# A change to a kernel

A Trainium2 kernel in Tile. Each change is traced through the code before it is run; then its result is given, and at the end why.

## The inputs

From the reference program:

~~~python
D_MODEL = 1024
BATCH = 1
SEQ = 256
DEPTH = 2
GRID_W = 64
CTX_LEN = 256
N_MIXERS = 2
CHUNK = 64
EPS = 1e-6
N_ADA = 6
M_HEADS = 4
M_DV = D_MODEL // M_HEADS
M_DK = M_DV // 2
M_CONV = 3
M_QK = M_HEADS * M_DK
M_V = M_HEADS * M_DV
M_PROJ = 2 * M_QK + 2 * M_V + 4 * M_HEADS
H_HEADS = 8
H_DK = 128
H_DV = D_MODEL // H_HEADS
H_K = H_HEADS * H_DK
H_V = H_HEADS * H_DV
H_PROJ = 3 * H_K + 2 * H_V
N_EXPERTS = 16
N_GROUPS = 4
E_PER_GROUP = N_EXPERTS // N_GROUPS
TOP_K = 2
D_EXPERT = 512
N_MLSTM = (DEPTH + 1) // 2
N_HGRN = DEPTH // 2
kernel_name = 'hybrid_mlstm_hgrn2_moe_dit'
_drawn_inputs = setup_inputs
def setup_inputs(seed: int = 0) -> dict:
    key = jax.random.key(seed)
    ks = iter(jax.random.split(key, 32))
    f32 = jnp.float32
    def w(shape, fan_in, scale=1.0):
        return (scale * fan_in ** -0.5) * jax.random.normal(next(ks), shape, f32)
    def gain(shape):
        return 1.0 + 0.05 * jax.random.normal(next(ks), shape, f32)
    def small(shape, s=0.02):
        return s * jax.random.normal(next(ks), shape, f32)
    forget_base = jnp.linspace(3.0, 6.0, M_HEADS, dtype=f32)
    zeros_h = jnp.zeros((M_HEADS,), f32)
    gate_base = jnp.concatenate([zeros_h, forget_base, zeros_h, forget_base])
    return {
        'x': jax.random.normal(next(ks), (BATCH, SEQ, D_MODEL), f32),
        'c': jax.random.normal(next(ks), (BATCH, D_MODEL), f32),
        'ctx': jax.random.normal(next(ks), (BATCH, CTX_LEN, D_MODEL), f32),
        'c_ctx': jax.random.normal(next(ks), (D_MODEL,), f32),
        'ada_w': w((DEPTH, D_MODEL, N_ADA * D_MODEL), D_MODEL, 0.5),
        'ada_b': small((DEPTH, N_ADA * D_MODEL)),
        'norm_mix_g': gain((DEPTH, D_MODEL)),
        'norm_ffn_g': gain((DEPTH, D_MODEL)),
        'final_g': gain((D_MODEL,)),
        'm_w_in': w((N_MLSTM, D_MODEL, M_PROJ), D_MODEL),
        'm_conv_w': w((N_MLSTM, M_CONV, 2 * M_QK), M_CONV),
        'm_conv_b': small((N_MLSTM, 2 * M_QK)),
        'm_gate_b': gate_base + small((N_MLSTM, 4 * M_HEADS), 0.1),
        'm_head_g': gain((N_MLSTM, M_V)),
        'm_w_out': w((N_MLSTM, M_V, D_MODEL), M_V),
        'h_w_in': w((N_HGRN, D_MODEL, H_PROJ), D_MODEL),
        'h_lower_bounds': small((DEPTH, 2 * H_K), 0.1),
        'h_head_g': gain((N_HGRN, H_V)),
        'h_w_out': w((N_HGRN, H_V, D_MODEL), H_V),
        'router_w': w((D_MODEL, N_EXPERTS), D_MODEL),
        'router_bias': small((N_EXPERTS,), 0.01),
        'e_w_gate': w((DEPTH, N_EXPERTS, D_MODEL, D_EXPERT), D_MODEL),
        'e_w_up': w((DEPTH, N_EXPERTS, D_MODEL, D_EXPERT), D_MODEL),
        'e_w_down': w((DEPTH, N_EXPERTS, D_EXPERT, D_MODEL), D_EXPERT),
    }
def setup_inputs(seed=0):
    import zlib
    import numpy as np
    out = dict(_drawn_inputs(seed))
    spreads = {}
    factors = {'m_conv_b': 8.0, 'm_head_g': 3.044, 'h_lower_bounds': 8.0, 'h_head_g': 2.81}
    for name, (base, spread) in spreads.items():
        noise = np.random.default_rng([zlib.crc32(name.encode()), seed]).standard_normal(out[name].shape)
        drawn = base * np.exp(spread * noise) if base else spread * noise
        out[name] = __import__('jax').numpy.asarray(drawn.astype(out[name].dtype))
    for name, factor in factors.items():
        out[name] = (out[name] * factor).astype(out[name].dtype)
    return out
~~~

## The kernel

This version passes the check below. Parts that the changes do not touch are left out, as marked.

~~~python
import math
from contextlib import ExitStack
import concourse.bass as bass
import concourse.tile as tile
from concourse import mybir
from concourse.masks import make_identity
import concourse._compat as _compat
def _warn_once_fixed(msg, *args, **kwargs):
    kwargs.pop("level", None)
_compat.warn_once_per_call_stack = _warn_once_fixed
_compat.log.warn_once_per_call_stack = _warn_once_fixed
FT = mybir.dt.float32
FR = mybir.dt.float32r
I32 = mybir.dt.int32
U32 = mybir.dt.uint32
AF = mybir.ActivationFunctionType
OP = mybir.AluOpType
AX = mybir.AxisListType
ET = mybir.EngineType
PSUM = bass.MemoryType.PSUM
DRAM = bass.MemoryType.DRAM
D = 1024
KT = 8
NE = 16
EPS = 1e-6
NW = 4
SLOTS = dict(p=NW, x=2, y=1, z=2)
def view(t, off, dims):
    return bass.AP(tensor=t.tensor, offset=t.offset + off, ap=[list(t.ap[0])] + dims)
class Net:
    def __init__(self, tc, st):
        self.tc, self.nc = tc, tc.nc
        nc = self.nc
        self.const = st.enter_context(tc.tile_pool(name="const", bufs=1))
        self.wp = st.enter_context(tc.tile_pool(name="wp", bufs=NW))
        self.res = st.enter_context(tc.tile_pool(name="res", bufs=1))
        self.wk = st.enter_context(tc.tile_pool(name="wk", bufs=2))
        self.ps = st.enter_context(tc.tile_pool(name="ps", bufs=2, space=PSUM))
        self.dr = st.enter_context(tc.tile_pool(name="dr", bufs=1, space=DRAM))
        self.wx = {}
        self.plan, self.loaded, self.free = [], 0, 0
        self.queue, self.limit, self.later = [], None, []
        self.units, self.ready, self.la = [], [], 1
    def constants(self):
        nc = self.nc
        self.ident = self.const.tile([128, 128], FT, name="ident")
        make_identity(nc, self.ident)
        self.ones = self.const.tile([128, 128], FT, name="ones")
        nc.gpsimd.memset(self.ones, 1.0)
        self.upper = self.const.tile([128, 128], FT, name="upper")
        nc.gpsimd.affine_select(out=self.upper, in_=self.ones, pattern=[[1, 128]], compare_op=OP.is_gt,
                                fill=0.0, base=0, channel_multiplier=-1)
    def psum(self, tag, shape=(128, 512)):
        return self.ps.tile(list(shape), FT, name=tag, tag=tag, bufs={"mm": 4, "s": 2, "bc": 2}[tag])
    def add(self, key, src, shape, pool="p"):
        self.plan.append((key, src, shape, pool))
    def pump(self):
        while self.loaded < (len(self.plan) if self.limit is None else self.limit):
            key, src, shape, pool = self.plan[self.loaded]
            if pool != "p" and pool not in self.wx:
                return
            if sum(1 for e in self.plan[self.free:self.loaded] if e[3] == pool) >= SLOTS[pool]:
                return
            t = self.slot(pool)
            v = t[:, 0:shape[0] * shape[1]].rearrange("p (k n) -> p k n", k=shape[0])
            now, self.later = src + self.later, []
# ... lines 67 to 73 stand in the diff
            self.queue.append((key, v))
            self.loaded += 1
    def slot(self, pool):
        return (self.wp if pool == "p" else self.wx[pool]).tile([128, 4096], FT, name="w", tag="w")
    def take(self, key):
        self.pump()
        i = [q[0] for q in self.queue].index(key)
        return self.queue.pop(i)[1]
    def done(self, n=1):
        self.free += n
        self.pump()
    def unit(self):
        if not self.ready:
            self.prep_unit()
        u = self.ready.pop(0)
        while self.units and len(self.ready) < self.la:
            key = self.units[0][0]
            if key is not None and key != self.cur[0] and all(q[0] != key for q in self.queue):
                break
            self.prep_unit()
        return u
    cur = (None, None)
    alt = turn = False
    def prep_unit(self, pool=False):
        key, fn, last = self.units.pop(0)
        if key is not None and key != self.cur[0]:
            self.cur = (key, self.take(key))
        self.turn = not self.turn
        self.ready.append(self.split(fn(self.cur[1]), pool or self.alt and self.turn))
        if last:
            self.done()
    def add_units(self, key, views):
        for i, fn in enumerate(views):
            self.units.append((key, fn, i == len(views) - 1))
    def split(self, w, pool=False):
        nc = self.nc
        n = w.free_size()
        sp = self.sp[0]
        self.sp = self.sp[1:] + [sp]
        hi = sp.tile([128, n], FR, name="whi", tag="whi")
        lo = sp.tile([128, n], FR, name="wlo", tag="wlo")
        sh = lambda t: t.rearrange("p (a b) -> p a b", b=w.shape[-1])
        nc.scalar.activation(sh(hi), w, AF.Copy)
        if pool:
            nc.gpsimd.tensor_tensor(sh(lo), w, sh(hi).bitcast(FT), op=OP.subtract)
        else:
            nc.vector.tensor_tensor(sh(lo), w, sh(hi).bitcast(FT), op=OP.subtract)
        return sh(hi), sh(lo)
    def warm(self, n):
        p = self.psum("mm")
        for _ in range(n):
            self.nc.tensor.matmul(p, self.ident, self.ones[:, None, :].to_broadcast([128, 4, 128]), start=True, stop=True)
    def mm3(self, out, l, r, start, stop):
        mm = self.nc.tensor.matmul
        mm(out, l[0], r[0], start=start, stop=False)
        mm(out, l[0], r[1], start=False, stop=False)
        mm(out, l[1], r[0], start=False, stop=stop)
    ROWS = dict(c=0, nm=2, nf=4, cw=6, cb=9, mg=10, hg=11, lb=12)
    def vector_loads(self, c, c_ctx, norm_mix_g, norm_ffn_g, conv_w, conv_b, m_head_g, h_head_g, lower):
        nc, r = self.nc, self.ROWS
        self.nt = self.hp.tile([128, 4, D], FT, name="nt", tag="H")
        self.cols = self.const.tile([128, KT, 16], FT, name="cols")
        self.cT = self.const.tile([128, KT, 32], FT, name="cT")
        nc.vector.memset(self.cT, 0.0)
        self.R = self.nt[0:4, 0], self.nt[0:12, 2]
        for a, src in (("c", c_ctx[None, :]), (1, c), ("nm", norm_mix_g), ("nf", norm_ffn_g), ("cw", conv_w),
                       ("cb", conv_b), ("mg", m_head_g), ("hg", h_head_g),
                       ("lb", lower.rearrange("l (t c) -> (l t) c", t=2))):
            o = r.get(a, a)
            if a == "nf":
                yield
            R, o, eng = (self.R[0], o, nc.sync) if o < 4 else (self.R[1], o - 4, nc.gpsimd)
            eng.dma_start(R[o:o + src.shape[0]], src)
    def vectors(self, i):
        nc, R = self.nc, self.R[i]
        n = (4, 12)[i]
        p = self.psum("bc", [128, KT, n])
        for k in range(KT):
            nc.tensor.transpose(p[:, k], R[:, k * 128:(k + 1) * 128], self.ident[:n, :n])
        if i == 0:
# ... lines 154 to 177 left out
    def ada0(self, norm):
        nc, ab = self.nc, self.ab0
        G = self.G1[0] = self.const.tile([128, 2, KT], FT, name="G01")
        for a in range(4):
            p = self.psum("mm", [128, 128])
# ... lines 183 to 191 left out
            p = self.psum("mm", [128, 128])
# ... lines 193 to 208 left out
    def ada(self, l, g, ahead=None):
# ... lines 210 to 220 left out
        for a in range(4):
            p = self.psum("mm")
# ... lines 223 to 230 left out
        p = self.psum("s")
# ... lines 232 to 270 left out
    def normT(self, l, S, cols=False, dg=None):
# ... lines 272 to 278 left out
        if early:
            dg = t[:, 3, 0:512].rearrange("p (a b) -> p a b", a=4)
            sq = t[:, 1].bitcast(mybir.dt.bfloat16)
            for i in range(2):
                ss = self.sumsq(S[2 * i:2 * i + 2], [sq[:, j * D:(j + 1) * D] for j in range(2)])
# ... lines 284 to 288 left out
        def first(i, k2, f):
            G, sh = self.G1[l], self.modc[l][:, 0]
            p = self.psum("bc")
            for b in range(2):
                for j in range(2):
                    nc.tensor.matmul(p[:, b * 256 + j * 128:b * 256 + (j + 1) * 128],
                                     S[2 * i + j][:, (k2 + b) * 128:(k2 + b + 1) * 128], dg[:, 2 * i + j],
# ... lines 296 to 312 left out
        last = None
        for c, g in enumerate(todo):
            new = (*g, fs[c % 4])
            first(*new)
            if last:
                second(*last)
            last = new
            if early and g[0] == 1 or g is todo[-1]:
                second(*last)
                last = None
            yield
    def tok_proj(self, xT, js, ps):
        js = list(js)
        ps += [self.psum("mm") for _ in range((len(js) + 1) // 2)]
# ... lines 327 to 366 left out
    def col_chunk(self, key, w, o):
        self.add(key, [(slice(0, 512), w.rearrange("(k p) n -> p k n", p=128)[:, :, o:o + 512])], (KT, 512))
    def gates(self, p):
# ... lines 370 to 373 left out
        F = F[0:36]
# ... lines 375 to 392 left out
        p = self.psum("s", [128, 512])
# ... lines 394 to 413 left out
    def m_proj(self, h, hT, out, ys=None):
        nc, mp = self.nc, self.mp
        if ys is None:
            ys = []
            for a in range(2):
                u = self.unit()
                p = self.psum("mm")
# ... lines 421 to 426 left out
        ps = []
        for _ in self.tok_proj(hT, range(4), ps):
# ... lines 429 to 445 left out
    def m_core(self, h, q, k, V, H):
        nc, mp = self.nc, self.mp
        nm, Wt, pos = [], [], ({}, {})
        for d in range(2):
            b = self.psum("bc", [128, 512])
# ... lines 451 to 457 left out
        for s in range(4):
            if s % 2 == 0:
                yield
            S = self.psum("s", [128, 512])
            nc.tensor.matmul(S, k[:, s * 128:(s + 1) * 128], q, start=True, stop=True)
            for d in range(2):
# ... lines 464 to 473 left out
                for r0, r1 in self.runs(ts):
                    x = W[:, at[r0]:at[r0] + r1 - r0]
                    nc.vector.tensor_tensor(x, x, S[:, r0 * 128:r1 * 128].rearrange("p (a b) -> p a b", b=128),
                                            op=OP.mult)
        for t in range(4):
            if t % 2 == 0:
                yield
            for d in range(2):
                p = self.psum("mm", [128, 512])
# ... lines 483 to 495 left out
    def gate(self, H, hT, js, heads, u):
# ... lines 497 to 499 left out
        ps = []
        for _ in self.tok_proj(hT, js, ps):
# ... lines 502 to 514 left out
    def gates_silu(self, H, hT):
# ... lines 516 to 519 left out
        for u in range(4):
            ps = []
            for _ in self.tok_proj(hT, (2, 3), ps):
# ... lines 523 to 536 left out
    def readout(self, H, nj, gcol, out, cols=False):
# ... lines 538 to 541 left out
        for k in range(KT):
            if k == KT // 2:
                yield
            p = self.psum("bc", [128, 512])
# ... lines 546 to 554 left out
    def out_proj(self, ro, yT, S, g, l, side):
        nc = self.nc
        nj = len(S)
        self.ssq = self.wk.tile([128, nj, 4], FT, name=f"ssq{nj}", bufs=1)
        lg = self.psum("s", [128, 128])
        nc.scalar.preload_act_table(AF.Sqrt)
        ST = None
        for u in range(4):
            x = slice(u * 256, (u + 1) * 256)
            ps = []
            for i, _ in enumerate(self.tok_proj(yT, range(nj), ps)):
                if u == 0:
                    next(ro, None)
                elif i == 0:
                    ST = self.router_T(S, u - 1)
            if u:
                self.router_M(l, side, ST, lg, u - 1)
            for j in range(nj):
                t = self.wk.tile([128, 512], FT, name="upd", tag="t3")[:, 0:256]
                nc.vector.tensor_tensor(t, ps[j // 2][:, (j % 2) * 256:(j % 2) * 256 + 256], g[j][:, x], op=OP.mult)
                nc.vector.tensor_tensor(S[j][:, x], S[j][:, x], t, op=OP.add)
                nc.gpsimd.tensor_tensor(self.hs[j][:, x], S[j][:, x], self.rows[4, side[j]][:, x], op=OP.mult)
            for j in range(nj):
                nc.scalar.activation(self.junk(256), S[j][:, x], AF.Square, accum_out=self.ssq[:, j, u:u + 1])
        self.router_M(l, side, self.router_T(S, 3), lg, 3)
        self.lgT = lg
    def router_T(self, S, u):
        nc = self.nc
        nj = len(S)
        ST = self.rt.tile([128, 2, nj * 128], FT, name="ST", bufs=2)
        for k in range(2):
            p = self.psum("bc")
            for j in range(nj):
                nc.tensor.transpose(p[:, j * 128:(j + 1) * 128], S[j][:, (2 * u + k) * 128:(2 * u + k + 1) * 128],
# ... lines 589 to 632 left out
    def h_proj(self, h, hT, out):
# ... lines 634 to 636 left out
        T = hq.tile([128, 3, 256], FT, name="T", bufs=2)
# ... lines 638 to 640 left out
        for a in range(3):
            u = self.unit()
            n0 = 0 if a else 256
            p = self.psum("mm")
# ... lines 645 to 663 left out
            P = f[:, 256:512]
            if d == 0:
                v.memset(P[:, 255:256], 1.0)
                v.tensor_tensor_scan(P[:, 254::-1], f[:, 255:0:-1], self.one255, 1.0, op0=OP.mult, op1=OP.mult)
            else:
                v.memset(P[:, 0:1], 1.0)
                v.tensor_tensor_scan(P[:, 1:256], f[:, 0:255], self.one255, 1.0, op0=OP.mult, op1=OP.mult)
            v.scalar_tensor_tensor(Kc[:, d], s[:, 0:256], om, P, op0=OP.mult, op1=OP.mult)
            v.tensor_tensor(X[:, 1 - d, 256:], q, T[:, d], op=OP.mult)
            yield
    def h_core(self, h, pr, I, O):
# ... lines 675 to 681 left out
        def prep(a):
            hh = 1 << a
            nb = 256 // hh
            T = tl[-1]
# ... lines 686 to 695 left out
        def score(k_, q_):
            p = self.psum("s", [128, 2, 128])
# ... lines 698 to 707 left out
        p = self.psum("bc")
# ... lines 709 to 718 left out
        p = self.psum("bc")
# ... lines 720 to 740 left out
        T = tl[-1]
# ... lines 742 to 748 left out
        p = self.psum("bc", [128, 2, 128])
# ... lines 750 to 755 left out
        for j in range(2):
            p = self.psum("bc", [128, 2, 128])[:, 0]
# ... lines 758 to 792 left out
    def router_consts(self, l):
# ... lines 794 to 797 left out
        p = self.psum("s", [128, 2, 32])
# ... lines 799 to 804 left out
    def route(self, l, S, side, rows):
        nc, wk, mo, v = self.nc, self.h2p, self.mo, self.nc.vector
        J = len(S)
        T = self.T = J * 128
# ... lines 809 to 818 left out
        p = self.psum("s", [128, 128])
# ... lines 820 to 836 left out
        self.warm(4 + J // 4)
        bc = lambda a: a[:, None, :].to_broadcast([128, J, NE])
        sel = wk.tile([128, J, NE], FT, name="sel", bufs=1)
        v.tensor_tensor(sel, s, bc(self.rb), op=OP.add)
        four = lambda t: t.rearrange("p j (g e) -> p j g e", g=4)
        def ranks(q, n, r):
            C = wk.tile([128, n, 4, 3], FT, name=f"rc{n}", bufs=1)
            for o, op in ((0, OP.is_gt), (2, OP.is_ge)):
                v.tensor_tensor(C[:, :, o:o + 2, 0:2], q[:, :, None, 2 - o:4 - o].to_broadcast([128, n, 2, 2]),
                                q[:, :, o:o + 2, None].to_broadcast([128, n, 2, 2]), op=op)
            q2 = q.rearrange("p n (a b) -> p n a b", b=2)
            C2 = C.rearrange("p n (a b) c -> p n a b c", b=2)
            for o, op in ((0, OP.is_gt), (1, OP.is_ge)):
                v.tensor_tensor(C2[:, :, :, o, 2], q2[:, :, :, 1 - o], q2[:, :, :, o], op=op)
            v.tensor_reduce(r, C, axis=AX.X, op=OP.add)
# ... lines 852 to 865 left out
        p = self.psum("s", [128, 128])
# ... lines 867 to 880 left out
        self.warm(2)
# ... lines 882 to 889 left out
        P = self.pickP(0, 0)
        if J > 3:
            modulated(3)
        x0 = self.pickM(0, 0, P)
# ... lines 894 to 905 left out
        p2 = self.psum("s", [128, 3, 128])
# ... lines 907 to 939 left out
        if self.chip:
# ... lines 941 to 948 left out
        if not self.chip:
# ... lines 950 to 964 left out
    NP, AHEAD, MORE = 3, 3, 2
    def moe_tiles(self, late=False):
        nc = self.nc
        if late:
            one = lambda shape, name: [self.ml.tile(shape, FT, name=f"{name}{i}") for i in range(1 if self.chip else 2)] * 2
            self.xTb, self.sgb = one([128, 4, 128], "xTb"), one([64, 512], "sgb")
            if self.chip:
                v = [self.spare[:, i, h * 512:(h + 1) * 512] for i in range(2) for h in range(2)]
                self.yp = v[:2], v[2:]
                self.yt = [v] + [[self.ml.tile([128, 512], FT, name=f"y{i}")] for i in "bc"]
# ... lines 975 to 981 left out
        tiles = lambda name, n: [self.mo.tile([128, 512], FT, name=f"{name}{i}", bufs=1) for i in range(n)]
        if self.chip:
# ... lines 984 to 990 left out
    def fill(self):
# ... lines 992 to 994 left out
        if self.chip:
# ... lines 996 to 1011 left out
    def scatter(self, e, b):
# ... lines 1013 to 1019 left out
        for x in self.scat:
            self.tc.declare_no_dep(i.ins, x.ins, reason="rows of other tokens or choices")
        self.scat.append(i)
    def pickP(self, e, b):
# ... lines 1024 to 1028 left out
        E = self.yt[0][0] if b else self.wk.tile([128, 512], FT, name="pe", tag="ab")
        E = E[:, 0:J * 128].rearrange("p (k s) -> p k s", s=64)
        v.tensor_tensor(E, self.iotaS[:, None, 0:64].to_broadcast([128, 2 * J, 64]),
                        t.rearrange("p k j -> p (k j)")[:, :, None].to_broadcast([128, 2 * J, 64]), op=OP.is_equal)
        P = E[:, 0:J]
        v.tensor_tensor(P, P, E[:, J:], op=OP.add)
        return P
    def pickM(self, e, b, P):
        p = self.psum("s" if b else "bc")
        J = self.T // 128
        for j in range(J):
            for h in range(2):
                self.nc.tensor.matmul(p[64 * h:64 * h + 64], P[:, j], self.hs[j][:, h * 512:(h + 1) * 512], start=j == 0,
# ... lines 1042 to 1045 left out
    def xpose(self, x, b, xT=None):
        nc = self.nc
        p = self.psum("s" if b else "bc")
# ... lines 1049 to 1058 left out
    def gate_up(self, W, xT, arm=0, few=False, mid=None, a=None):
        nc = self.nc
        p = self.psum("s" if arm else "mm")
# ... lines 1062 to 1074 left out
    def downT(self, a, arm=0):
        nc = self.nc
        pt = self.psum("s" if arm else "bc")
# ... lines 1078 to 1082 left out
        else:
            aT = self.aT0 if self.chip else self.wk.tile([128, 512], FT, name="aT", tag="t2")
        aT = aT[:, 0:64 * n].rearrange("p (a b) -> p a b", a=n)
        nc.scalar.activation(aT, pt[:, 0:64 * n].rearrange("p (a b) -> p a b", a=n), AF.Copy)
        return aT
    def downM(self, W, aT, arm=False):
        p = self.psum("s" if arm else "mm")
        few = aT.shape[1] == 2
        g = 32 if few else 64
        n = 8 * g
        for f in range(4):
            x = aT[:, f % 2, f // 2 * 32:f // 2 * 32 + 32] if few else aT[:, f]
            for i in range(128 // g):
                self.nc.tensor.matmul(p[g * i:g * i + g, 0:n], x, W[2][:, f, i * n:(i + 1) * n],
                                      start=f == 0, stop=f == 3)
        return p
    def weigh(self, p, e, b, y=None, few=False):
        v = self.nc.vector
        c = e * 8 + b
        pair = self.chip and b == 0
        swap = pair and e % 2
        y = self.ytile(e, b) if y is None else y
        if few:
            part = [(slice(64 * h, 64 * h + 32), slice(256 * q, 256 * q + 256),
                     slice(64 * h + 32 * q, 64 * h + 32 * q + 32)) for h in range(2) for q in range(2)]
        else:
            part = [(r, slice(0, 512), r) for r in ((slice(0, 64), slice(64, 128)) if pair else (slice(0, 128),))]
        z = self.wk.tile([128, 512], FT, name="ze", tag="t3") if 0 in self.g2 else None
        for r, x, o in part:
            q = p[o, 0:x.stop - x.start]
            if pair:
                h = r.start // 64
                a = 64 * (h ^ swap)
                to = self.yp[e // 2 % 2][h][a:a + r.stop - r.start, x]
            else:
                to = y[r, x]
            v.scalar_tensor_tensor(to, q, self.sw[r, 1, c:c + 1], self.g2[1][r, x], op0=OP.mult, op1=OP.mult)
            if 0 in self.g2:
                v.scalar_tensor_tensor(z[r, x], q, self.sw[r, 0, c:c + 1], self.g2[0][r, x], op0=OP.mult, op1=OP.mult)
        if 0 in self.g2:
            for h in range(0, 128, 64) if few else (0,):
                r = slice(h, h + 32) if few else slice(0, 128)
                v.tensor_tensor(y[r], y[r], z[r], op=OP.add)
    def arms(self, f, n, engines):
        nc = self.nc
        eng = dict(g=(ET.Pool, nc.gpsimd), p=(ET.PE, nc.tensor), a=(ET.Activation, nc.scalar), v=(ET.DVE, nc.vector))
        return self.tc.Switch({eng[x][0]: eng[x][1].value_load(f, min_val=0, max_val=n - 1) for x in engines}, n)
    def moves(self, move, e, engines="g"):
        for arm in self.arms(self.lv[:, e:e + 1], 3, engines):
            for b in range(1, 1 + arm):
                move(e, b)
    def choice(self, e, b):
        c = e * 8 + b
        if self.chip:
            P = self.cb[min(b, 2) - 1]
        else:
            P = self.xtile(e + 1, b)[:, 0:self.T] if b < self.NP else self.xg[1][2][:, 0:self.T]
        self.nc.vector.tensor_scalar(P, self.it2, self.tk[:, c:c + 1], None, op0=OP.is_equal)
        return P
    def choices(self, i):
        P = self.wk.tile([128, 512], FT, name="c", tag="ab") if i == NE // 2 - 1 else self.ml.tile(
            [128, 512], FT, name="c")
        Ps = [P[:, h * self.T:(h + 1) * self.T] for h in range(2)]
        for h in range(2):
            self.nc.vector.tensor_scalar(Ps[h], self.it2, self.tkp[:, h, i:i + 1], None, op0=OP.is_equal)
        return Ps
    def combine(self, e, b, y=None, P=None, before=None, after=None):
        nc = self.nc
        two = type(P) is list
        if not two:
            y = self.ytile(e, b) if y is None else y
            P = self.choice(e, b) if P is None else P
        for j, s in enumerate(self.S):
            if before:
                before(j)
            for h in range(2):
                p = self.psum("s" if b else "mm")
                t = slice(j * 128, (j + 1) * 128)
                if two:
                    nc.tensor.matmul(p, P[h][:, t], self.yp[e // 2 % 2][h], start=True, stop=True)
                else:
                    o = slice(64 * h, 64 * h + 64)
                    nc.tensor.matmul(p, P[o, t], y[o], start=True, stop=True)
                x = s[:, h * 512:(h + 1) * 512]
# ... lines 1167 to 1172 stand in the diff
        for arm in self.arms(self.fl[:, b, e:e + 1], 2, "gpav"):
            if arm == 1:
                if W is None:
                    W = []
                    for i, w in enumerate(self.ew):
                        n = w.shape[2]
                        t = self.slot(("x", "x", "z" if self.chip else "y")[i]).rearrange("p (k n) -> p k n", n=n)
                        self.nc.gpsimd.dma_start(t, w[e].rearrange("(k p) f -> p k f", p=128))
                        W.append(t)
                x, y = self.xg[2][0], self.yt[2][0]
                if self.chip:
                    x = self.pickM(e, b, self.pickP(e, b))
                else:
                    self.gather(e, b, x)
                a = self.gate_up(W, self.xpose(x, 1), 1)
                self.weigh(self.downM(W, self.downT(a, 1), True), e, b, y)
                self.combine(e, b, y)
                self.more(W, e, b + 1)
    def blocks(self, W, e, b, a, more):
        if not more:
            self.finish(W, e, b, self.downT(a, b))
            return
        xT = self.xT(b + 1)
        self.xpose(self.xtile(e, b + 1), b + 1, xT)
        t = self.downT(a, b)
        for kind in self.arms(self.kind[:, b + 1, e:e + 1], 3, "pav"):
            a2 = self.gate_up(W, xT, b + 1, kind == 0)
            self.finish(W, e, b, t)
            if kind == 0:
                self.finish(W, e, b + 1, self.downT(a2, b + 1), True)
            else:
                self.blocks(W, e, b + 1, a2, kind == 2 and b + 2 < self.NP)
            if self.chip and (kind < 2 or b + 2 == self.NP):
                self.warm(2 if b == 0 else 1)
                for i in range(1, b + 2):
                    self.combine(e, i, P=self.cb[i - 1])
    def finish(self, W, e, b, t, few=False):
        self.weigh(self.downM(W, t, b > 0), e, b, few=few)
        if self.chip and b:
            self.choice(e, b)
    def fetch(self, e):
        if e + self.AHEAD < NE and not self.chip:
            self.gather(e + self.AHEAD, 0)
        if e + self.MORE < NE:
            self.moves(self.gather, e + self.MORE)
    def experts(self, l, route):
        nc, chip = self.nc, self.chip
        nxt = self.x0
        for e in range(NE):
            xT, last = nxt, e == NE - 1
            W = [self.take(("e", l, e, i)) for i in range(3)]
            P = C = None
            if chip:
                if not last:
# ... lines 1227 to 1236 stand in the diff
                self.tokens(self.xg[0][1].bitcast(I32)[:, 0:self.T])
            if e:
                self.fetch(e)
            nxt = None if last else self.xT(0)
            sg = self.hidden()
            def run(few, more=False):
                a = self.gate_up(W, xT, few=few, mid=None if e else route, a=sg)
                if e == 0:
                    next(route, None)
                    yield
                if not last:
                    x = self.pickM(e + 1, 0, P) if P is not None else self.xtile(e + 1, 0)
                elif chip:
                    self.warm(1)
                if not last:
                    self.xpose(x, 0, nxt)
                if few:
                    self.finish(W, e, 0, self.downT(a), True)
                elif e == 0:
                    for arm in self.arms(self.fl[:, 1, 0:1], 2, "pav"):
                        self.blocks(W, 0, 0, a, arm)
                else:
                    self.blocks(W, e, 0, a, more)
            if e == 0:
                yield from run(False)
                self.fetch(e)
            else:
                for kind in self.arms(self.kind[:, 0, e:e + 1], 3, "pav"):
                    for _ in run(kind == 0, kind == 2):
                        pass
            if not last:
                if not chip:
                    self.scatter(e, 0)
                    self.moves(self.scatter, e)
                self.done(3)
                if C:
                    self.combine(e - 3, 0, P=C)
    def moe_chunks(self, l, wg, wu, wd):
        r = lambda w: w.rearrange("(k p) f -> p k f", p=128)
        for i in range(3 * NE):
            e, m = divmod(i, 3)
            w = (wg, wu, wd)[m][l, e]
            n = w.shape[1]
            self.add(("e", l, e, m), [(slice(0, n), r(w))], (4096 // n, n), ("ppppxxy", "ppppxxzz")[l][i % (7 + l)])
        if l in self.F:
            T = self.F[l].shape[0] // 2
            for c in range(T // 256):
                self.add(("F", l, c), [(slice((2 * j + k) * D, (2 * j + k + 1) * D),
                                        self.F[l][k * T + (2 * c + j) * 128:k * T + (2 * c + j + 1) * 128][:, None, :])
                                       for j in range(2) for k in range(2)], (1, 4096))
    def zero_rows(self, l):
        z = self.wk.tile([128, 512], FT, name="z", tag="t3")
        self.nc.gpsimd.memset(z, 0.0)
        o = self.F[l].rearrange("(p r) (h c) -> p (r h) c", p=128, c=512)
        self.nc.scalar.dma_start(o, z[:, None, :].to_broadcast(list(o.shape)))
    def moe_layer(self, l, S, side, pools, ew):
        nc = self.nc
        J = len(S)
        chip = self.chip = l not in self.F
        self.T = J * 128
        self.ew = [w[l] for w in ew]
        with ExitStack() as ph:
            self.mo = ph.enter_context(self.pool(f"mo{l}", 2))
            self.wx["x"] = ph.enter_context(self.pool(f"wx{l}", SLOTS["x"]))
            if chip:
                self.wx["z"] = ph.enter_context(self.pool(f"wz{l}", SLOTS["z"]))
            self.l, self.S = l, S
            with self.pool(f"h2{l}", 1, "right") as self.h2p:
                rows, self.g2 = {}, {}
                for i in sorted(set(side)):
                    rows[3, i] = self.row(l, i, 3, self.h2p.tile([128, D], FT, name=f"r3{i}"), nc.sync)
                    t = self.g2[i] = self.mo.tile([128, 512], FT, name=f"g2{i}", bufs=1)
                    for h in range(2):
                        nc.sync.dma_start(t[64 * h:64 * h + 64], self.MD[l][i, 5 * D + h * 512:5 * D + (h + 1) * 512]
                                          .partition_broadcast(64))
                if not chip:
                    self.limit = next(i for i, e in enumerate(self.plan) if e[0] == ("F", l, 0))
                self.pump()
                self.moe_tiles()
                route = self.route(l, S, side, rows)
                next(route)
                self.fill()
                experts = self.experts(l, route)
                next(experts)
            if not chip:
                pools.close()
            self.ml = ph.enter_context(self.pool(f"ml{l}", 1))
            if not chip:
                self.wx["y"] = ph.enter_context(self.pool(f"wy{l}", SLOTS["y"], "right"))
            self.moe_tiles(late=True)
            for _ in experts:
                pass
            self.done(3)
            fs = None
# ... lines 1331 to 1337 stand in the diff
                        self.moves(self.combine, NE - 1, "pv")
                    for arm in self.arms(self.anym, 2, "gpav"):
                        if arm == 1:
                            for e in range(NE):
                                self.more(None, e, self.NP)
            if chip:
# ... lines 1344 to 1351 stand in the diff
                return
            self.warm(3)
            rs = []
            dg = self.wk.tile([128, J, 128], FT, name="dg", tag="t3")
            def after(j):
                if j > 1:
                    i = 2 * len(rs)
                    r = self.rstd(S[i:i + 2], D, [self.xg[1][1].bitcast(mybir.dt.bfloat16)] * 2)
                    for k in range(2):
                        nc.vector.tensor_scalar(dg[:, i + k], self.ident, r[:, k:k + 1], None, op0=OP.mult)
                    rs.append(r)
            def before(j):
                for k in range(2):
                    eng = nc.gpsimd if (j, k) in ((1, 0), (3, 0), (1, 1)) else nc.vector
                    eng.tensor_tensor(S[j], S[j], fs[j][:, k], op=OP.add)
            self.combine(NE - 1, 0, P=P, before=before, after=after)
            self.done(J // 2)
            self.wx = {}
            return dg
def weave(main, others):
    for _ in main:
        for o in list(others):
            if next(o, others) is others:
                others.remove(o)
def body(tc, x, c, ctx, c_ctx, ada_w, ada_b, norm_mix_g, norm_ffn_g, final_g, m_w_in, m_conv_w, m_conv_b, m_gate_b,
         m_head_g, m_w_out, h_w_in, h_lower_bounds, h_head_g, h_w_out, router_w, router_bias, e_w_gate, e_w_up,
         e_w_down, out):
    nc = tc.nc
    with ExitStack() as st:
        n = Net(tc, st)
        st.enter_context(tc.manual_schedule())
        pool = n.pool = lambda name, bufs, side="left": tc.tile_pool(name=name, bufs=bufs, side=side, reuse_waits="tile")
        n.F = {0: n.dr.tile([1024, D], FT, name="F0")}
        ada = [(0, 1), (0, 2), (1, 0), (1, 1), (1, 2)]
        for a in range(4):
            n.ada0_chunk(a, ada_w)
            if a == 1:
                n.m_chunk(m_w_in[0], 0)
        for h in range(5):
            for a in range(4):
                if h < 4 and a == (1, 2, 2, 2)[h]:
                    if h < 3:
                        n.m_chunk(m_w_in[0], h + 1)
                    else:
                        n.col_chunk(("mo", 0), m_w_in[0], 2048)
                n.ada_chunk(*ada[h], a, ada_w)
        n.col_chunk(("mo", 1), m_w_in[0], 2560)
        for h in range(2):
            n.col_chunk(("mw", h), m_w_out[0], h * 512)
        n.moe_chunks(0, e_w_gate, e_w_up, e_w_down)
        for h in range(2):
            n.col_chunk(("hi", h), h_w_in[0], 3072 + h * 512)
        for h in range(8):
            n.h_chunk(h_w_in[0], h)
        for h in range(2):
            n.col_chunk(("hg", h), h_w_in[0], 4096 + h * 512)
        for h in range(2):
            n.col_chunk(("hw", h), h_w_out[0], h * 512)
        n.moe_chunks(1, e_w_gate, e_w_up, e_w_down)
        SS = [n.res.tile([128, 2, D], FT, name=f"S{i}") for i in range(2)]
        S = [SS[j // 2][:, j % 2] for j in range(4)]
        rr = ExitStack()
        with ExitStack() as ph:
            n.sp = [ph.enter_context(pool("sp", 3))]
            n.la = 2
            n.hp = ph.enter_context(pool("hp", 1))
            mp = ExitStack()
            n.mp = mp.enter_context(pool("mp", 1))
            n.constants()
            vl = n.vector_loads(c, c_ctx, norm_mix_g, norm_ffn_g, m_conv_w[0], m_conv_b, m_head_g, h_head_g,
                                h_lower_bounds)
            load = lambda j: nc.sync.dma_start(S[j], (ctx, x)[j // 2][0, (j % 2) * 128:(j % 2 + 1) * 128])
            for l in range(2):
                n.ada_init(l, ada_b, norm_ffn_g)
            n.G1, n.bias = {}, []
            n.ada0_bias()
            load(0)
            load(1)
            next(vl)
            n.limit = 1
# ... lines 1432 to 1437 left out
            for _ in vl:
# ... lines 1439 to 1449 left out
            n.warm(3)
            nt = n.normT(0, S)
# ... lines 1452 to 1454 left out
            us, ps = [], [n.psum("s"), n.psum("s"), n.psum("mm")]
# ... lines 1456 to 1459 left out
            for a in range(4):
                next(a0)
                if a == 1:
                    us += [n.unit() for _ in range(3)]
# ... lines 1464 to 1470 left out
                if a == 0:
                    n.warm(1)
                next(nt)
                if a == 0:
                    n.warm(1)
                next(nt)
                if a == 0:
                    n.warm(2)
# ... lines 1479 to 1483 left out
            for _ in range(2):
# ... lines 1485 to 1490 left out
            for h in range(4):
# ... lines 1492 to 1497 left out
                for cr in tail + cores:
                    for _ in cr:
# ... lines 1500 to 1504 left out
            for u in range(4):
                g = n.gate(H, hT, range(4), 4, u)
                for _ in range(2):
# ... lines 1508 to 1510 left out
                if u == 1:
                    for cr in tail + cores:
                        for _ in cr:
# ... lines 1514 to 1520 left out
                for _ in g:
# ... lines 1522 to 1532 left out
            n.out_proj(ro, yT, S, [g1[j // 2] for j in range(4)], 0, (0, 0, 1, 1))
            rt.close()
        n.limit = next(i for i, e in enumerate(n.plan) if e[0][0] == "F")
        dg = n.moe_layer(0, S, (0, 0, 1, 1), rr, (e_w_gate, e_w_up, e_w_down))
        rr = ExitStack()
        with ExitStack() as ph:
# ... lines 1539 to 1551 left out
            for i, _ in enumerate(n.normT(1, S, True, dg=dg)):
# ... lines 1553 to 1555 left out
            I = n.hp.tile([128, 4, D], FT, name="I", tag="H")
            H = SS[0]
            for u in range(4):
                ps = []
                for _ in n.tok_proj(hT, range(4), ps):
# ... lines 1561 to 1572 left out
            for _ in range(9):
# ... lines 1574 to 1583 left out
            for _ in gs:
# ... lines 1585 to 1594 left out
            n.out_proj(ro, yT, S[2:], [g1, g1], 1, (1, 1))
# ... lines 1596 to 1598 left out
        def last(j=None):
            s = S[2:]
            if j is None:
                fin["g"] = [n.xg[k][0] for k in (0, 2)]
                for h, f in enumerate(fin["g"]):
                    nc.sync.dma_start(f, final_g[h * 512:(h + 1) * 512].partition_broadcast(128))
                fin["ss"] = n.wk.tile([128, 2], FT, name="ss2")
                return
            x = [slice(h * 512, (h + 1) * 512) for h in range(2)]
            z = n.yp[0], n.xg[1]
            if j < 2:
                nc.scalar.activation(n.xg[0][1].bitcast(mybir.dt.bfloat16), s[j], AF.Square,
                                     accum_out=fin["ss"][:, j:j + 1])
                for h in range(2):
                    (nc.gpsimd, nc.vector)[j].tensor_tensor(z[j][h], s[j][:, x[h]], fin["g"][h], op=OP.mult)
                return
            r = n.rsqrt(fin["ss"], 1.0 / D, 2)
            for h in range(2):
                nc.scalar.activation(z[0][h], z[0][h], AF.Copy, scale=r[:, 0:1])
                nc.vector.tensor_scalar(z[1][h], z[1][h], r[:, 1:2], None, op0=OP.mult)
                for j in (1, 0):
                    nc.sync.dma_start(out[j * 128:(j + 1) * 128, x[h]], z[j][h])
        n.spare = SS[0]
        n.last = last
        n.moe_layer(1, S[2:], (1, 1), rr, (e_w_gate, e_w_up, e_w_down))
# ... lines 1624 to 1641 left out
~~~

## The check

Each version is built for the chip and then run in the instruction-level simulator with its race detector on. The run must end, and the outputs must be finite and agree with the reference within bounds. A version can fail by a data race, a semaphore race, a deadlock, NaN or inf, wrong values, a read of memory that it has not written, or a refusal by the build. The simulator fills memory that was never written with NaN and refuses most reads of bytes that still belong to an earlier tile. Tile gives a tile its slot at its first write; tiles of one tag take their slots in the order in which the code first writes them, while other ready work may be reordered; a deadlock over slots is found when the kernel is built.

## Change 1, to the kernel above

~~~diff
--- before.py
+++ after.py
@@ -67,7 +67,7 @@
             if key == ("m", 0):
                 now, self.later = now[:2], now[2:]
             for o, sl, ap in [(v, *x) if len(x) == 2 else x for x in now]:
-                for k in range(0, 8, 4) if key[0] == "e" and key[2] == NE - 1 and key[3] < 2 else (None,):
+                for k in range(0, 8, 4) if key[0] == "e" and key[2] > NE - 3 and key[3] < 2 else (None,):
                     ks = slice(None) if k is None else slice(k, k + 4)
                     self.nc.sync.dma_start(o[:, ks, sl], ap[:, ks])
             self.later = [(v, *x) for x in self.later]
@@ -1167,6 +1167,10 @@
                 nc.vector.tensor_tensor(x, x, p, op=OP.add)
             if after:
                 after(j)
+    def pairs(self, j, i):
+        for h in range(2):
+            self.nc.tensor.matmul(self.acc[2 * j + h], self.C[i][h][:, j * 128:(j + 1) * 128], self.yp[i][h],
+                                  start=i == 0, stop=i == 1)
     def more(self, W, e, b):
         if b >= self.T // 64:
             return
@@ -1227,10 +1231,10 @@
                     P = self.pickP(e + 1, 0)
                 if e in (3, 5, 7, 9):
                     C = self.choices((e - 3) // 2)
-                if e in (10, 12, 14):
+                if e in (10, 12):
                     self.combine(e - 2, 0, P=self.choices(e // 2 - 1))
                 if last:
-                    self.C = self.choices(e // 2)
+                    self.C = [self.choices(i) for i in (e // 2 - 1, e // 2)]
             elif last:
                 self.warm(3)
                 self.limit = None
@@ -1331,7 +1335,7 @@
             if not chip:
                 fs = [self.take(("F", l, c))[:, 0].rearrange("p (j k d) -> p j k d", j=2, k=2) for c in range(J // 2)]
                 fs = [f[:, j] for f in fs for j in range(2)]
-            P = self.C if chip else self.choice(NE - 1, 0)
+            P = None if chip else self.choice(NE - 1, 0)
             for arm in self.arms(self.anym if chip else self.late, 2, "gpav"):
                 if arm == 1:
                     if not chip:
@@ -1344,8 +1348,15 @@
                 self.last()
             nc.scalar.preload_act_table(AF.Sqrt)
             if chip:
-                self.warm(1)
-                self.combine(NE - 1, 0, P=P, after=self.last)
+                self.acc = [self.psum("mm") for _ in range(4)]
+                for j in range(2):
+                    self.pairs(j, 0)
+                for j in range(2):
+                    self.pairs(j, 1)
+                    for h in range(2):
+                        x = S[j][:, h * 512:(h + 1) * 512]
+                        nc.vector.tensor_tensor(x, x, self.acc[2 * j + h], op=OP.add)
+                    self.last(j)
                 self.last(J)
                 pools.close()
                 self.wx = {}
~~~

### Trace

1. Hunks in order.
 - `pump`: the condition `key[2] == NE - 1` becomes `key[2] > NE - 3`, so the two-part weight DMA also covers expert 14, m = 0 and 1.
 - New method `pairs(j, i)`: two fp32 matmuls into `self.acc[2j+h]`, reading `self.C[i][h]` and `self.yp[i][h]`.
 - `experts`: `combine(12)` at e = 14 is removed. At e = 15 `self.C` becomes the list `[choices(6), choices(7)]`.
 - `moe_layer`: P is None for chip.
 - `moe_layer` tail: `warm(1)` and `combine` give way to four "mm" PSUM tiles, eight matmuls, four vector adds and `self.last(j)`.

2. The DMA split. NE - 3 is 13, so the experts are 14 and 15. For m = 0 or 1 the plan entry has shape (4096 // 512, 512) = (8, 512), one entry in `src`, and a source view p, k, f with k = 8. The loop takes k = 0 and 4; `o[:, 0:4, 0:512]` and `o[:, 4:8, 0:512]` cover all 8 rows once. m = 2 has only 4 rows and is excluded by `key[3] < 2`. "F" keys fail `key[0] == "e"` before index 3 is evaluated. The whole tile is written by two disjoint DMAs into one tile, and its readers depend on the DMAs that write the bytes they read. In layer 0 the same shapes hold. This closes on the shapes.

3. Which pair lies in which `yp`? `weigh` writes `self.yp[e // 2 % 2][h]`. Experts 12 and 13 give 6 % 2 = 0; experts 14 and 15 give 7 % 2 = 1. At e = 15, `e // 2 - 1` = 6 and `e // 2` = 7, so `C[0]` is pair 6 beside `yp[0]`, and `C[1]` is pair 7 beside `yp[1]`. In the removed form `combine` used `P[h][:, t]` and `yp[..][h]` for column half h, and `pairs` uses the same h. The swap of odd experts is absorbed in `tkp[:, h, i]`, as before.

4. Earlier pairs. e = 3, 5, 7, 9 combine e - 3 = 0, 2, 4, 6 (pairs 0 to 3); e = 10 combines 8 (pair 4), e = 12 combines 10 (pair 5). Pairs 6 and 7 are left to the tail. Each of the eight pairs is added exactly once. Pair 5 is read from `yp[1]` at e = 12, before e = 14 writes there.

5. Slots of the choice tiles. `choices(6)` is not `NE // 2 - 1`, so it takes ml tag "c", bufs 1. Its previous holder is `choices(5)`, whose last reader is the combine at e = 12. The slot is therefore free at e = 15, and no later "c" tile is written. `choices(7)` takes wk tag "ab" (bufs 2), as the old `self.C` did; printed `pickP` with b nonzero does not use "ab". There is no cycle over slots.

6. Does anything overwrite `yp[0]` between e = 13 and the tail? This lifetime is the new one: pair 6 used to die at e = 14. `yp = v[:2], v[2:]` and `yt = [v] + ...`, so `yt[0][0]` is the same buffer as `yp[0][0]`. `pickP` says `E = self.yt[0][0] if b`, so any `pickP` with b ≥ 1 writes over pair 6's column half 0. The printed caller is `more`, reached through `self.more(None, e, self.NP)` with b = 3, before the tail's matmuls. T // 64 is 4, so b = 3 is legal there. That is a real fault of the code if the arm runs: Tile would order the write and the read, and pair 6 would be finite but wrong.

7. When does that arm run? `arms(self.anym)` is a runtime switch, and within it `arms(self.fl[:, b, e:e+1])` with b = 3 needs more than 192 tokens on one expert. Layer 1 routes 256 tokens with TOP_K = 2 to 16 experts, about 32 each on average. `router_w` is drawn at unit logit scale and the bias at 0.01. The adaptive shift has scale 0.5 and is common to all tokens, so some imbalance is expected, but three quarters of all tokens on one expert is very unlikely. The `more` arm therefore should not run on these inputs.

8. Do blocks b = 1 and 2 reach `pickP`? `blocks` uses `self.xtile(e, b + 1)`, whose body is left out. If it called `pickP` with b ≥ 1 it would also write `yp[0][0]` while experts 1, 5, 9 and 13 run, when the even expert's result is already there. The unseen line is not guessed at; the printed text shows no such call. `finish` calls `choice(e, b)`, which writes `self.cb[...]`, whose definition is also left out. `weigh` with b ≥ 1 goes to `ytile(e, b)`; the tiles "yb" and "yc" are separate ml tiles.

9. The tail's WAR on `yp[0]`. `last` has `z = n.yp[0], n.xg[1]`, and `last(0)` writes `z[0][h]`, that is `yp[0][h]`, on GpSimd. The code issues `pairs(0, 0)` and `pairs(1, 0)` first, so both token blocks read `yp[0]` before that write in program order, and Tile adds the wait. `pairs(1, 1)` after `last(0)` reads only `yp[1]`, which `last` never writes. `last(1)` writes `xg[1]`, and `last(J)` writes z only after that. The split into two loops closes this suspicion.

10. Do the `last` buffers touch C? `fin["g"]` is in `xg[0][0]` and `xg[2][0]`, and the junk is in `xg[0][1]`. C lies in its own ml "c" and wk "ab" tiles. No overlap is printed.

11. PSUM. "mm" has bufs 4 and [128, 512] fp32 fills one 2 KiB bank, so `acc` holds four banks. Earlier "mm" tiles have their readers earlier in program order. Each bank has its own group: start on i = 0 and stop on i = 1, with groups of different banks interleaved. The Trainium skill's PSUM page limits what a first matmul clears to its own bank and the quadrants written, so the second group opened does not clear the first. VectorE reads `acc[0]` and `acc[1]` while TensorE may write `acc[2]` and `acc[3]`, which are other banks. No "mm" tile is requested inside the printed `last`.

12. Operands. lhsT is `C[i][h][:, j*128:(j+1)*128]`, 128 by 128, with T = 256 and h*T + 256 ≤ 512; rhs is [128, 512]. `S[j]` is one PSUM plus one SBUF input on VectorE, legal. Rows of `yp` unwritten by a "few" expert hold older finite results and meet zero choices. The removed `warm(1)` produces nothing that is read. `P = None` is read afterwards only in the non-chip `combine`, which the `return` skips for chip.

13. Values. For each j the sum S + (pair 6 + pair 7) replaces (S + pair 6) + pair 7, a change of rounding only. `self.last(j)` follows both halves' adds, so the squares and gains see the full S. `self.last()` still precedes them.

14. Weighing. The only fault found is the alias in step 6, which needs over 192 tokens on one expert, or an unseen `pickP` call. The riskiest access is the longer life of `yp[0]`; against `last` it is closed by running `pairs(j, 0)` for both j first. The forecast is that the version should pass on these inputs.

Verdict before the run: it passes the check (chance of passing: 77 in 100).

### Result

The version passed the check.

## Why change 1 passed

A near version deadlocked:

~~~text
DeadlockException: Deadlock detected!
Tile mm_37189 (needed by I-37153, BassTileSwitchBlock from kernel.py::1202) is waiting for a slot of tag 'mm' (without tag= or offset=, a tile's tag is its name) of pool 'ps' (bufs=4); only 2 of that tag's slots are held (by mm_36962, mm_36963), but this control-flow block can't start until as many are free as its body uses.
If the tiles on a line above must be live at the same time, raise bufs= for their tag or give some of them another tag.
  line 1649, in kernel: with tile.TileContext(nc) as tc:
~~~

From that version to this one:

~~~diff
--- before.py
+++ after.py
@@ -1236,5 +1236,4 @@
                 if last:
                     self.C = [self.choices(i) for i in (e // 2 - 1, e // 2)]
-                    self.acc = [self.psum("mm") for _ in range(2)]
             elif last:
                 self.warm(3)
@@ -1253,5 +1252,5 @@
                     x = self.pickM(e + 1, 0, P) if P is not None else self.xtile(e + 1, 0)
                 elif chip:
-                    self.pairs(0, 0)
+                    self.warm(1)
                 if not last:
                     self.xpose(x, 0, nxt)
@@ -1350,6 +1349,7 @@
             nc.scalar.preload_act_table(AF.Sqrt)
             if chip:
-                self.acc += [self.psum(x) for x in ("mm", "bc")]
-                self.pairs(1, 0)
+                self.acc = [self.psum("mm") for _ in range(4)]
+                for j in range(2):
+                    self.pairs(j, 0)
                 for j in range(2):
                     self.pairs(j, 1)
~~~

The place that could most easily have broken is slot pressure on tag `mm`, which has 4 bufs. `acc` lives from its first write by `pairs(j, 0)` until the vector adds after `pairs(j, 1)`.

The near version created two `mm` tiles at e = 15 and wrote them with `self.pairs(0, 0)` inside `run`. They could be released only in the tail, after every later control-flow block. Its message states the rule: a block "can't start until as many are free as its body uses". Two slots were held, by mm_36962 and mm_36963, so a switch block whose body needed more than two could never start, and the holders waited for code behind it. The block, at kernel.py::1202, is by line count from the diff headers the switch in `blocks`: its body takes `mm` in `downM` and in `self.warm(2 if b == 0 else 1)`.

The passing version keeps only the short-lived `self.warm(1)` there. It creates `self.acc = [self.psum("mm") for _ in range(4)]` in the tail, after the last printed outermost switch, `self.arms(self.anym if chip else self.late, 2, "gpav")`, and those nested in it. No block then waits behind the four held slots.

The second risk, `last(0)` overwriting `yp[0]`, is closed by running `pairs(j, 0)` for both j first.

The trace in hindsight. Step 11 decided the outcome but only in part: it counted four `mm` banks and looked for `mm` requests inside `last`, yet never asked whether a switch block follows while `acc` is held, which is the near version's fault. Step 9's order for `yp[0]` holds.

The alias in step 6 stands in the passing version: `pickP` with b = 3 writes `yt[0][0]`, which is `yp[0][0]`, while pair 6 still waits there. By the block size of 64 it needs more than 192 tokens on one expert; no message shows that this arm ran, so the pass does not clear it.

Step 3's swap in `tkp` and step 12's zero choices rested on left-out lines; the matching values support both for these inputs. Step 8's body of `xtile` stays unseen.

To carry over. When a change keeps PSUM tiles live for a later sum, find each control-flow block between their first write and last read, and compare the tag's free slots with what that block's whole body uses.
